# A change to a kernel

A Trainium2 kernel in Tile for eight cores. Each change is traced through the code before it is run; then its result is given, and at the end why.

## The reference

~~~python
import jax, jax.numpy as jnp
from jax import lax
import numpy as np
D_MODEL = 1024
BATCH = 1
SEQ = 1024
DEPTH = 1
N_Q_HEADS = 8
N_KV_HEADS = 2
HEAD_DIM = 64
Q_GROUP = N_Q_HEADS // N_KV_HEADS
ATT_WIDTH = N_Q_HEADS * HEAD_DIM
KV_WIDTH = N_KV_HEADS * HEAD_DIM
WINDOW = 128
ATT_BLOCK = 128
SGU_WIDTH = D_MODEL // 2
SGU_GROUPS = 8
SGU_GROUP_DIM = SGU_WIDTH // SGU_GROUPS
SGU_CHUNK = 128
N_BRANCHES = 2
IN_WIDTH = ATT_WIDTH + 2 * KV_WIDTH + 2 * SGU_WIDTH + N_BRANCHES * D_MODEL
D_FF = 256 * ((8 * D_MODEL // 3 + 255) // 256)
CONV_WIDTH = 3
NORM_EPS = 1e-6
NEG_INF = -1e30
kernel_name = "hybrid_gated_swa_sgu_convffn"
def rmsnorm(x, gain):
    xf = x.astype(jnp.float32)
    y = xf * lax.rsqrt(jnp.mean(xf * xf, axis=-1, keepdims=True) + NORM_EPS)
    return (y * gain.astype(jnp.float32)).astype(x.dtype)
def alibi_slopes():
    return jnp.exp2(-8.0 * (jnp.arange(N_Q_HEADS, dtype=jnp.float32) + 1.0) / N_Q_HEADS)
def sliding_window_attention(q, k, v, q_gain, k_gain, sinks):
    B, S, _ = q.shape
    nb = S // ATT_BLOCK
    q = rmsnorm(q.reshape(B, S, N_Q_HEADS, HEAD_DIM), q_gain)
    k = rmsnorm(k.reshape(B, S, N_KV_HEADS, HEAD_DIM), k_gain)
    v = v.reshape(B, S, N_KV_HEADS, HEAD_DIM)
    qb = q.reshape(B, nb, ATT_BLOCK, N_KV_HEADS, Q_GROUP, HEAD_DIM)
    def band(t):
        tp = jnp.pad(t, ((0, 0), (ATT_BLOCK, 0), (0, 0), (0, 0)))
        tp = tp.reshape(B, nb + 1, ATT_BLOCK, N_KV_HEADS, HEAD_DIM)
        return jnp.concatenate([tp[:, :-1], tp[:, 1:]], axis=2)
    kb, vb = band(k), band(v)
    scores = jnp.einsum('bnqhgd,bnkhd->bnhgqk', qb, kb,
                        preferred_element_type=jnp.float32) * (HEAD_DIM ** -0.5)
    qi = jnp.arange(ATT_BLOCK)[:, None]
    kj = jnp.arange(2 * ATT_BLOCK)[None, :]
    dist = qi + ATT_BLOCK - kj
    key_pos = jnp.arange(nb)[:, None] * ATT_BLOCK - ATT_BLOCK + kj
    valid = ((dist >= 0) & (dist < WINDOW))[None] & (key_pos >= 0)[:, None, :]
    slopes = alibi_slopes().reshape(N_KV_HEADS, Q_GROUP)
    alibi = -slopes[:, :, None, None] * dist.astype(jnp.float32)[None, None]
    scores = jnp.where(valid[None, :, None, None], scores + alibi[None, None], NEG_INF)
    sink = jnp.broadcast_to(
        sinks.astype(jnp.float32).reshape(1, 1, N_KV_HEADS, Q_GROUP, 1, 1),
        scores.shape[:-1] + (1,))
    probs = jax.nn.softmax(jnp.concatenate([scores, sink], axis=-1), axis=-1)[..., :-1]
    out = jnp.einsum('bnhgqk,bnkhd->bnqhgd', probs.astype(v.dtype), vb)
    return out.reshape(B, S, ATT_WIDTH)
def chunked_spatial_gating(u, v, sgu_gain, w_s, b_s):
    B, S, _ = u.shape
    nc = S // SGU_CHUNK
    u = jax.nn.gelu(u)
    v = rmsnorm(jax.nn.gelu(v), sgu_gain)
    vc = v.reshape(B, nc, SGU_CHUNK, SGU_GROUPS, SGU_GROUP_DIM)
    causal = jnp.tril(jnp.ones((SGU_CHUNK, SGU_CHUNK), dtype=bool))
    w = jnp.where(causal[None], w_s, 0)
    mixed = jnp.einsum('gij,bcjgd->bcigd', w, vc) + b_s.T[:, :, None]
    return u * mixed.reshape(B, S, SGU_WIDTH)
def conv_gated_mlp(h, w_up, conv_w, conv_b, w_down):
    S = h.shape[1]
    z = h @ w_up
    zp = jnp.pad(z, ((0, 0), (CONV_WIDTH - 1, 0), (0, 0)))
    zc = conv_b
    for tap in range(CONV_WIDTH):
        zc = zc + conv_w[tap] * zp[:, tap:tap + S]
    gate, val = jnp.split(zc, 2, axis=-1)
    return (jax.nn.silu(gate) * val) @ w_down
def setup_float32(seed: int = 0) -> dict:
    key = jax.random.key(0)
    ks = jax.random.split(key, 20)
    f32 = jnp.float32
    def nrm(k, shape, scale):
        return jax.random.normal(k, shape, f32) * scale
    return {
        "x": nrm(ks[0], (BATCH, SEQ, D_MODEL), 1.0),
        "mix_norm": 1.0 + nrm(ks[1], (DEPTH, D_MODEL), 0.05),
        "w_in": nrm(ks[2], (DEPTH, D_MODEL, IN_WIDTH), D_MODEL ** -0.5),
        "q_norm": 1.0 + nrm(ks[3], (DEPTH, HEAD_DIM), 0.05),
        "k_norm": 1.0 + nrm(ks[4], (DEPTH, HEAD_DIM), 0.05),
        "sinks": nrm(ks[5], (DEPTH, N_Q_HEADS), 0.5),
        "sgu_norm": 1.0 + nrm(ks[6], (DEPTH, SGU_WIDTH), 0.05),
        "w_s": nrm(ks[7], (DEPTH, SGU_GROUPS, SGU_CHUNK, SGU_CHUNK), SGU_CHUNK ** -0.5),
        "b_s": 1.0 + nrm(ks[8], (DEPTH, SGU_GROUPS, SGU_CHUNK), 0.1),
        "w_oa": nrm(ks[9], (DEPTH, ATT_WIDTH, D_MODEL), ATT_WIDTH ** -0.5),
        "w_ob": nrm(ks[10], (DEPTH, SGU_WIDTH, D_MODEL), SGU_WIDTH ** -0.5),
        "w_out": nrm(ks[11], (DEPTH, D_MODEL, D_MODEL), D_MODEL ** -0.5),
        "ffn_norm": 1.0 + nrm(ks[12], (DEPTH, D_MODEL), 0.05),
        "w_up": nrm(ks[13], (DEPTH, D_MODEL, 2 * D_FF), D_MODEL ** -0.5),
        "conv_w": nrm(ks[14], (DEPTH, CONV_WIDTH, 2 * D_FF), CONV_WIDTH ** -0.5),
        "conv_b": nrm(ks[15], (DEPTH, 2 * D_FF), 0.02),
        "w_down": nrm(ks[16], (DEPTH, D_FF, D_MODEL), D_FF ** -0.5),
    }
def reference_float32(x, mix_norm, w_in, q_norm, k_norm, sinks, sgu_norm, w_s, b_s,
              w_oa, w_ob, w_out, ffn_norm, w_up, conv_w, conv_b, w_down):
    splits = (ATT_WIDTH,
              ATT_WIDTH + KV_WIDTH,
              ATT_WIDTH + 2 * KV_WIDTH,
              ATT_WIDTH + 2 * KV_WIDTH + SGU_WIDTH,
              ATT_WIDTH + 2 * KV_WIDTH + 2 * SGU_WIDTH,
              ATT_WIDTH + 2 * KV_WIDTH + 2 * SGU_WIDTH + D_MODEL)
    for l in range(DEPTH):
        h = rmsnorm(x, mix_norm[l])
        proj = h @ w_in[l]
        q, k, v, su, sv, g_a, g_b = jnp.split(proj, splits, axis=-1)
        y_att = sliding_window_attention(q, k, v, q_norm[l], k_norm[l], sinks[l])
        y_sgu = chunked_spatial_gating(su, sv, sgu_norm[l], w_s[l], b_s[l])
        merged = (jax.nn.sigmoid(g_a) * (y_att @ w_oa[l])
                  + jax.nn.sigmoid(g_b) * (y_sgu @ w_ob[l]))
        x = x + merged @ w_out[l]
        x = x + conv_gated_mlp(rmsnorm(x, ffn_norm[l]), w_up[l], conv_w[l], conv_b[l], w_down[l])
    return x
_drawn_inputs = setup_float32
def setup_float32(seed=0):
    import zlib
    import numpy as np
    out = dict(_drawn_inputs(seed))
    spreads = {}
    factors = {'q_norm': 7.881, 'k_norm': 8.0, 'sinks': 200.0, 'sgu_norm': 4.398, 'conv_b': 4.12}
    for name, (base, spread) in spreads.items():
        noise = np.random.default_rng([zlib.crc32(name.encode()), seed]).standard_normal(out[name].shape)
        drawn = base * np.exp(spread * noise) if base else spread * noise
        out[name] = __import__('jax').numpy.asarray(drawn.astype(out[name].dtype))
    for name, factor in factors.items():
        out[name] = (out[name] * factor).astype(out[name].dtype)
    return out
def setup_inputs():
    return {k: jnp.asarray(v).astype(jnp.bfloat16) for k, v in setup_float32(0).items()}
def reference(**inputs):
    out = reference_float32(**{k: v.astype(jnp.float32) for k, v in inputs.items()})
    return jax.tree.map(lambda v: v.astype(jnp.bfloat16), out)
~~~

## The kernel

This version passes the check below. Lines that stand in the diff are not repeated here, as marked.

~~~python
import numpy as np
import ml_dtypes
from concourse import bass, mybir
from concourse.kernels.custom_comms.operand import get_peer_info
from concourse.libnrt import ArmIdentity
G = [list(range(8))]
ARMS = [ArmIdentity(k, n=128) for k in range(128)]
PA = {a.logical: a.pa for a in ARMS}
BF = mybir.dt.bfloat16
F32 = mybir.dt.float32
A = mybir.AluOpType
AF = mybir.ActivationFunctionType
# ... lines 13 to 18 stand in the diff
    shape[dim] = n
    return ap.broadcast_to(shape)
def input_shard_spec():
    return {}
def _consts():
    bf = ml_dtypes.bfloat16
    i = np.arange(128)
    m_own = (i[:, None] <= i[None, :]).astype(np.float32)
    big = np.concatenate([np.eye(128), m_own, 1.0 - m_own], 1)
    slopes = 2.0 ** -(np.arange(8) + 1.0)
    feat = np.zeros((8, 128, 22))
    for c in range(8):
        for b in range(2):
            for h in range(4):
                s = slopes[c % 2 * 4 + h]
                feat[c, :, (b * 4 + h) * 2] = -s * (b * 128 + i)
                feat[c, :, (b * 4 + h) * 2 + 1] = s
        for b in range(3):
            feat[c, :, 16 + b * 2] = 1.0
            feat[c, :, 17 + b * 2] = -1e30 if c < 2 and b == 0 else i + (b - 1) * 128.0
    mask = (i[None, :] <= i[:, None]).astype(np.int32)
    ind = np.zeros((4, 2, 128))
    for g in range(4):
        ind[g, g // 2, (g % 2) * 64:(g % 2) * 64 + 64] = 1.0
    return big.astype(bf), feat.reshape(1024, 22).astype(bf), mask, ind.reshape(4, 256).astype(bf)
def kernel(tc, ins, outs):
    nc = tc.nc
    out = outs[0]
    big_h, feat_h, mask_h, ind_h = _consts()
    big_d = nc.inline_tensor(big_h, name="c_big")
    feat_d = nc.inline_tensor(feat_h, name="c_feat")
    mask_d = nc.inline_tensor(mask_h, name="c_mask")
    ind_d = nc.inline_tensor(ind_h, name="c_ind")
    x = ins["x"][0]
    w_in = ins["w_in"][0].rearrange("(a p) f -> p a f", p=128)
    w_oa = ins["w_oa"][0].rearrange("(a p) f -> p a f", p=128)
    w_ob = ins["w_ob"][0].rearrange("(a p) f -> p a f", p=128)
# ... lines 56 to 67 stand in the diff
    SYNC = mybir.DependencyInfo(mybir.DependencyClass.Sync, mybir.DependencyReason.SCHED_ONLY)
    with tc.sbuf_pool(name="sb", bufs=1) as sb, tc.sbuf_pool(name="wp", bufs=22) as wp, \
            tc.psum_pool(name="ps", bufs=8) as ps:
# ... lines 71 to 80 stand in the diff
        def ld_cols(src, off, dyn=None):
            t = wtile([128, 8, 256])
            sl = bass.ds(dyn + off, 256) if dyn is not None else slice(off, off + 256)
            for k in range(2):
# ... lines 85 to 90 stand in the diff
        nc.scalar.dma_start(out=big[:], in_=big_d[:, :])
        ident = big[:, 0:128]
# ... lines 93 to 103 stand in the diff
        mask = sb.tile([128, 128], mybir.dt.int32, name="mask")
# ... lines 105 to 113 stand in the diff
        nc.sync.dma_start(out=snk[:], in_=bc(ins["sinks"][:, bass.ds(half * 4, 4)], 0, 128))
        ld(xs[0][:], x[bass.ds(prv * 128, 128), :])
        win["sv"] = ld_cols(w_in, 1280, half * 256)
        wsr = sb.tile([128, 4, 128], BF, name="wsr")
        ld(wsr[:], ins["w_s"][0][bass.ds(half * 4, 4)].rearrange("g i j -> i g j"))
        sgg = sb.tile([128, 256], BF, name="sgg")
        nc.sync.dma_start(out=sgg[:], in_=bc(ins["sgu_norm"][:, bass.ds(half * 256, 256)], 0, 128))
# ... lines 121 to 129 stand in the diff
            t = wtile([128, 4, 512])
            for k, hs in enumerate((half, other)):
                ld(t[:, k * 2:k * 2 + 2, :], src[:, bass.ds(hs * 2, 2), bass.ds(half * 512, 512)])
            wab.append(t)
        wo = []
        for n in range(2):
            t = wtile([128, 4, 512])
            for k in range(2):
                ld(t[:, k * 2:k * 2 + 2, :], w_o[:, bass.ds(half * 4 + k * 2, 2), n * 512:(n + 1) * 512])
# ... lines 139 to 159 stand in the diff
        for j in range(6):
            k0, k1 = j * 2, min(j * 2 + 2, NFF)
            t = wtile([128, 2, 1024])
            for k in range(k0, k1):
                ld(t[:, k - k0:k - k0 + 1, :], w_dn[:, bass.ds(half * NFF + k, 1), :])
                wd[k] = t[:, k - k0, :]
        gsr = sb.tile([128, 2], F32, name="gsr")
        yl = sb.tile([128, 2, 2, 256], BF, name="yl")
        yr = sb.tile([128, 2, 2, 256], BF, name="yr")
        xr = sb.tile([128, 2, 512], BF, name="xr")
        hr = sb.tile([128, 8, 128], BF, name="hr")
        hal = sb.tile([128, 2, 16], BF, name="hal")
        dr = sb.tile([128, 2, 512], BF, name="dr")
        evs = [sb.tile([128, 8, b - a], BF, name=f"ev{i}") for i, (a, b) in enumerate(CH)]
# ... lines 174 to 179 stand in the diff
                n *= d
            nc.gpsimd.tensor_scalar(dst, src, eps, None, A.add)
            nc.gpsimd.tensor_tensor(dst, dst, nhalf[:, 0:n], A.pow)
        with tc.collective(replica_groups=G,
                           shared_outs=[gsr[:], yr[:, 0], yr[:, 1], xr[:, 0], xr[:, 1], hr[:], hal[:, 0], hal[:, 1], dr[:, 0], dr[:, 1]]
                           + [e[:] for e in evs],
                           sems=10 + len(CH)) as cc, \
                tc.manual_schedule(engines={E.PE, E.Activation, E.DVE, E.Pool, E.SP}):
            s_gs, s_ya, s_ys, s_x0, s_x1, s_h0, s_ho, s_hp, s_d0, s_d1 = cc.sems[0:10]
            s_o = cc.sems[10:]
            def send(arm, to, dst, src, sem):
                info = get_peer_info(arm.pa, PA[to])
                cc.remote_dma(dst, src, remote_sem=sem, pid=info.peer_pid,
                              routing_id=info.peer_routing_id, dma_engine_mask=info.peer_dma_mask)
            def inc(src, dst):
                return bin(get_peer_info(PA[src], PA[dst]).peer_dma_mask).count("1")
            def pair_send(dst, src, sem):
# ... lines 197 to 203 stand in the diff
                sq = sb.tile([128, 1024], BF, name="scr", tag="scr", bufs=2)
# ... lines 205 to 217 stand in the diff
                for hh in range(2):
                    pt = bank(BF, 512)
                    for a in range(4):
                        c = hh * 4 + a
                        nc.tensor.transpose(pt[:, a * 128:(a + 1) * 128], xn[:, c * 128:(c + 1) * 128], ident)
                    if hh == 0:
                        nc.vector.tensor_tensor(hx[:, 0:4, b, :], pt[:].rearrange("p (a t) -> p a t", a=4),
                                                bc(pv[:, 0:4].unsqueeze(2), 2, 128), A.mult)
# ... lines 226 to 231 stand in the diff
            stats(1)
            stats(2)
            normed(1)
# ... lines 235 to 271 stand in the diff
            kss = sb.tile([128, 3], F32, name="kss")
# ... lines 273 to 282 stand in the diff
                    nc.tensor.matmul(SV[:, b * 256:(b + 1) * 256], hx[:, k, 1 + b, :], win["sv"][:, k, :], start=k == 0, stop=k == 7)
            qT = sb.tile([66, 8, 128], BF, name="qT")
            for g in range(2):
                qTp = bank(BF, 512)
                for hh in range(4):
                    nc.tensor.transpose(qTp[0:66, hh * 128:(hh + 1) * 128], qa[:, g * 4 + hh, :], ident)
                nc.scalar.activation(qT[:, g * 4:g * 4 + 4, :].rearrange("p h t -> p (h t)"), qTp[0:66, :], AF.Identity, scale=qsc[:])
            kTp = bank(BF, 384)
            for j in range(3):
                nc.tensor.transpose(kTp[0:66, j * 128:(j + 1) * 128], ka[:, j, :], ident)
            kT = sb.tile([66, 3, 128], BF, name="kT")
            nc.scalar.copy(kT[:].rearrange("p j t -> p (j t)"), kTp[0:66, :])
            wT = sb.tile([128, 4, 128], BF, name="wT")
            wTp = bank(BF, 512)
            for g in range(4):
                nc.tensor.transpose(wTp[:, g * 128:(g + 1) * 128], wsr[:, g, :], ident)
            nc.vector.tensor_tensor(wT[:], wTp[:].rearrange("p (g i) -> p g i", g=4), bc(m_own.unsqueeze(1), 1, 4), A.mult)
            tg = [sb.tile([128, 4, 256], F32, name=f"tg{s}") for s in range(2)]
            gps = {}
            def gates(s, c):
                gp = bank()
                for t in range(2):
                    for k in range(8):
                        nc.tensor.matmul(gp[:, t * 256:(t + 1) * 256], win["g", s, c][:, k, t * 128:(t + 1) * 128], hx[:, k, 1:3, :],
                                         start=k == 0, stop=k == 7)
                gps[s, c] = gp
            def gtanh(s, c):
                nc.scalar.activation(tg[s][:, c * 2:c * 2 + 2, :].rearrange("p c t -> p (c t)"), gps[s, c][:], AF.Tanh, scale=0.5)
            negm = sb.tile([128, 8], F32, name="negm")
            den = sb.tile([128, 8], F32, name="den")
            es = sb.tile([128, 8], F32, name="es")
            rec = sb.tile([128, 8], F32, name="rec")
            P = sb.tile([128, 8, 128], BF, name="P")
            sps = []
            for b in range(2):
                sp = bank()
                so = bank()
                sps.append((sp, so))
# ... lines 321 to 326 stand in the diff
                sp3 = sp[:].rearrange("p (h t) -> p h t", h=4)
# ... lines 328 to 340 stand in the diff
            gates(0, 0)
            gv = sb.tile([128, 2, 256], F32, name="gv")
            gss = sb.tile([128, 2], F32, name="gss")
            gsq = sb.tile([128, 2, 256], F32, name="scr", tag="scr", bufs=2)
            nc.scalar.activation(gv[:].rearrange("p b c -> p (b c)"), SV[:], AF.Gelu_apprx_tanh)
# ... lines 346 to 359 stand in the diff
            PT3 = PTp[:].rearrange("p (h t) -> p h t", h=8)
            for h in range(8):
                nc.tensor.transpose(PTp[:, h * 128:(h + 1) * 128], P[:, h, :], ident)
            for b in range(2):
# ... lines 364 to 371 stand in the diff
                    o = yp[par * 64:(par + 1) * 64, b * 256:(b + 1) * 256]
                    for j, pt in enumerate((PTv, PTo)):
                        nc.tensor.matmul(o, vb[:, b + j, :], pt[:, b * 4 + par:b * 4 + 4:2, :],
# ... lines 375 to 382 stand in the diff
            rstd(grs[:], grs[:], 512e-6)
            nc.gpsimd.tensor_scalar(grs[:], grs[:], 512.0 ** 0.5, None, A.mult)
            vn = sb.tile([128, 2, 256], BF, name="vn")
            for b in range(2):
                nc.vector.scalar_tensor_tensor(vn[:, b, :], gv[:, b, :], grs[:, b:b + 1], sgg[:], A.mult, A.mult)
            mp = bank()
            for t in range(2):
                nc.tensor.matmul(mp[:, t * 256:(t + 1) * 256], ind[:, t, :], bsp[:], start=t == 0, stop=False, skip_group_check=True)
            for t in range(2):
                for b in range(2):
                    for par in range(2):
                        g = t * 2 + par
                        nc.tensor.matmul(mp[par * 64:(par + 1) * 64, t * 256 + b * 128:t * 256 + (b + 1) * 128],
# ... lines 396 to 403 stand in the diff
                if not rem:
                    mm[s, c] = bank()
                yy = yr if rem else yl
                for t in range(2):
                    for k in range(2):
# ... lines 409 to 427 stand in the diff
                om = bank()
                for k in range(4):
                    nc.tensor.matmul(om[:], mT4[:, k, bass.ds(pother, 1), :], wo[n][:, k, :], start=k == 0, stop=k == 3)
                nc.scalar.copy(xsn[:, n], om[:])
                pair_send(xr[:, n], xsn[:, n], (s_x0, s_x1)[n])
            x2 = sb.tile([128, 1024], F32, name="x2")
            x2b = sb.tile([128, 1024], BF, name="x2b")
            s2 = sb.tile([128, 2], F32, name="s2")
            sq2 = sb.tile([128, 1024], BF, name="scr", tag="scr", bufs=2)
            ow = []
            for n in range(2):
                om = bank()
# ... lines 440 to 460 stand in the diff
                tp = bank()
                for t in range(4):
# ... lines 463 to 469 stand in the diff
            for arm in tc.SwitchCoreId(n=128, engines=[E.Pool]):
                L = arm.logical
                r = L % 8
                if r % 2 == 0:
                    send(arm, L + 1, hal[:, 1], hl[:], s_ho)
                    nc.gpsimd.tensor_copy(hal[:, 0], hl[:])
                elif r < 7:
                    send(arm, L + 1, hal[:, 1], hl[:], s_ho)
                    send(arm, L + 2, hal[:, 0], hl[:], s_hp)
                if r > 0:
                    cc.wait_inc(s_ho, inc(L - 1, L), acquire=[hal[:, 1]])
                if r > 1 and r % 2 == 1:
                    cc.wait_inc(s_hp, inc(L - 2, L), acquire=[hal[:, 0]])
# ... lines 483 to 488 stand in the diff
            zs = {}
            EARLY = 3
            def up_own(i):
# ... lines 492 to 498 stand in the diff
                        nc.tensor.matmul(zs[v, i][:, 0:132], wup_of[v, i][:, k, :], H[:, k, 0:132], start=k == 0, stop=k == 7)
            def up(i):
                for v in range(2):
                    zs[v, i] = bank()
                    for k in range(8):
                        nc.tensor.matmul(zs[v, i][:, 0:260], wup_of[v, i][:, k, :], H[:, k, :], start=k == 0, stop=k == 7)
            def conv(i):
# ... lines 506 to 523 stand in the diff
            for i in range(NFF):
                if i < EARLY:
                    up_rest(i)
                else:
                    up(i)
                cv = conv(i)
                if prev is not None:
                    glu(i - 1, prev)
                prev = cv
            glu(NFF - 1, prev)
            dsn = sb.tile([128, 2, 512], BF, name="dsn")
            ob = [bank(), bank()]
            for n in range(2):
                for k in range(NFF - 1):
                    nc.tensor.matmul(ob[n][:], gT[:, 0, k, :], wd[k][:, n * 512:(n + 1) * 512], start=k == 0, stop=False)
            for n in range(2):
                nc.tensor.matmul(ob[n][:], gT[:, 0, NFF - 1, :], wd[NFF - 1][:, n * 512:(n + 1) * 512], start=False, stop=True)
                nc.scalar.copy(dsn[:, n], ob[n][:])
                pair_send(dr[:, n], dsn[:, n], (s_d0, s_d1)[n])
            for n in range(2):
                cc.wait_inc((s_d0, s_d1)[n], 16, acquire=[dr[:, n]])
                nc.vector.tensor_tensor(x2[:, n * 512:(n + 1) * 512], x2[:, n * 512:(n + 1) * 512], dr[:, n], A.add)
            for ci, (a, b) in enumerate(CH):
                o = bank(F32, b - a)
                for k in range(NFF):
                    nc.tensor.matmul(o[:], gT[:, 1, k, :], wd[k][:, a:b], start=k == 0, stop=k == NFF - 1)
                yt = sb.tile([128, b - a], BF, name=f"yt{ci}")
                nc.vector.tensor_tensor(yt[:], o[:], x2[:, a:b], A.add)
                for arm in tc.SwitchCoreId(n=128, engines=[E.Pool, E.SP]):
                    L = arm.logical
                    r = L % 8
                    send(arm, L - r, evs[ci][:, r, :], yt[:], s_o[ci])
                    if r == 0:
                        cc.wait_inc(s_o[ci], sum(inc(L + j, L) for j in range(8)), acquire=[evs[ci][:]])
                        nc.sync.dma_start(out=out[0].rearrange("(r p) f -> p r f", r=8)[:, :, a:b], in_=evs[ci][:])
~~~

## The check

Each version is built for the chip and then run in the instruction-level simulator with its race detector on. The run must end, and the outputs must be finite and agree with the reference within bounds. A version can fail by a data race, a semaphore race, a deadlock, NaN or inf, wrong values, a read of memory that it has not written, or a refusal by the build. The simulator fills memory that was never written with NaN and refuses most reads of bytes that still belong to an earlier tile. Tile gives a tile its slot at its first write; tiles of one tag take their slots in the order in which the code first writes them, while other ready work may be reordered; a deadlock over slots is found when the kernel is built.

## Change 1, to the kernel above

~~~diff
--- before.py
+++ after.py
@@ -13,6 +13,7 @@
 AX = mybir.AxisListType
 NFF = 11
 LIM = 4
+NWARM = 12
 CH = [(0, 256), (256, 512), (512, 768), (768, 1024)]
 def bc(ap, dim, n):
     shape = list(ap.shape)
@@ -56,12 +57,6 @@
     w_o = ins["w_out"][0].rearrange("(a p) f -> p a f", p=128)
     w_up = ins["w_up"][0].rearrange("(a p) f -> p a f", p=128)
     w_dn = ins["w_down"][0].rearrange("(a p) f -> p a f", p=128)
-    pid = nc.sync.partition_id()
-    half = pid % 2
-    other = (half + 1) % 2
-    pair0 = (pid + 8 - half) % 8
-    pair1 = (pair0 + 1) % 8
-    prv = (pair0 + 7) % 8
     phalf = nc.tensor.partition_id() % 2
     pother = (phalf + 1) % 2
     E = mybir.EngineType
@@ -71,10 +66,10 @@
         def bank(dt=F32, n=512):
             return ps.tile([128, n], dt, name="bank", tag="bank")
         loads = []
-        def ld(out, in_):
+        def ld(out, in_, lim=LIM):
             i = nc.sync.dma_start(out=out, in_=in_)
-            if len(loads) >= LIM:
-                tc.add_manual_dep(i.ins, loads[-LIM].ins.name, SYNC, reason="bounded queue")
+            if len(loads) >= lim:
+                tc.add_manual_dep(i.ins, loads[-lim].ins.name, SYNC, reason="bounded queue")
             loads.append(i)
         def wtile(shape):
             return wp.tile(shape, BF, name="wchunk", tag="wchunk")
@@ -85,6 +80,14 @@
                 ld(t[:, k * 4:(k + 1) * 4, :], src[:, k * 4:(k + 1) * 4, sl])
             return t
         xs = [sb.tile([128, 1024], BF, name=f"x{b}") for b in range(3)]
+        win = {}
+        win["kv"] = ld_cols(w_in, 512)
+        pid = nc.sync.partition_id()
+        half = pid % 2
+        pair0 = (pid + 8 - half) % 8
+        pair1 = (pair0 + 1) % 8
+        prv = (pair0 + 7) % 8
+        other = (half + 1) % 2
         ld(xs[1][:], x[bass.ds(pair0 * 128, 128), :])
         ld(xs[2][:], x[bass.ds(pair1 * 128, 128), :])
         big = sb.tile([128, 384], BF, name="big")
@@ -93,11 +96,11 @@
         m_own = big[:, 128:256]
         m_prev = big[:, 256:384]
         prm0 = sb.tile([16, 128], BF, name="prm0")
-        prm = sb.tile([88, 128], BF, name="prm")
+        prm = sb.tile([NFF, 8, 128], BF, name="prm")
         nc.scalar.dma_start(out=prm0[0:8, :], in_=ins["mix_norm"][0].rearrange("(a f) -> a f", f=128))
         nc.scalar.dma_start(out=prm0[8:16, :], in_=ins["ffn_norm"][0].rearrange("(a f) -> a f", f=128))
-        cw = ins["conv_w"][0].rearrange("t (v h f) -> t v h f", v=2, h=2)
-        cb = ins["conv_b"][0].rearrange("(v h f) -> v h f", v=2, h=2)
+        cw = ins["conv_w"][0].rearrange("t (v h i f) -> (t v) h i f", v=2, h=2, f=128)
+        cb = ins["conv_b"][0].rearrange("(v h i f) -> v h i f", v=2, h=2, f=128)
         gqk = sb.tile([64, 2], BF, name="gqk")
         nc.scalar.dma_start(out=gqk[:, 0:1], in_=ins["q_norm"][0].rearrange("(d o) -> d o", o=1))
         nc.scalar.dma_start(out=gqk[:, 1:2], in_=ins["k_norm"][0].rearrange("(d o) -> d o", o=1))
@@ -105,9 +108,7 @@
         nc.scalar.dma_start(out=mask[:], in_=mask_d[:, :])
         ind = sb.tile([4, 2, 128], BF, name="ind")
         nc.scalar.dma_start(out=ind[:], in_=ind_d[:, :].rearrange("g (t c) -> g t c", t=2))
-        win = {}
         win["q"] = ld_cols(w_in, 0, half * 256)
-        win["kv"] = ld_cols(w_in, 512)
         feat = sb.tile([128, 22], BF, name="feat")
         nc.sync.dma_start(out=feat[:], in_=feat_d[bass.ds(pid * 128, 128), :])
         snk = sb.tile([128, 4], BF, name="snk")
@@ -121,9 +122,8 @@
         bsp = sb.tile([4, 2, 128], BF, name="bsp")
         for b in range(2):
             nc.sync.dma_start(out=bsp[:, b, :], in_=ins["b_s"][0][bass.ds(half * 4, 4), :])
-        win["g", 0, 0] = ld_cols(w_in, 1792, half * 512)
         win["su"] = ld_cols(w_in, 768, half * 256)
-        for s, c in ((0, 1), (1, 0), (1, 1)):
+        for s, c in ((0, 0), (0, 1), (1, 0), (1, 1)):
             win["g", s, c] = ld_cols(w_in, 1792 + s * 1024 + c * 256, half * 512)
         wab = []
         for src in (w_oa, w_ob):
@@ -139,21 +139,16 @@
             wo.append(t)
         xo = sb.tile([128, 1024], BF, name="xo")
         ld(xo[:], x[bass.ds(pid * 128, 128), :])
-        for t in range(3):
-            for v in range(2):
-                nc.sync.dma_start(out=prm[(t * 2 + v) * NFF:(t * 2 + v + 1) * NFF, :],
-                                  in_=cw[t, v][bass.ds(half, 1)].rearrange("o (i f) -> (o i) f", f=128))
-        for v in range(2):
-            nc.sync.dma_start(out=prm[(6 + v) * NFF:(7 + v) * NFF, :],
-                              in_=cb[v][bass.ds(half, 1)].rearrange("o (i f) -> (o i) f", f=128))
+        nc.sync.dma_start(out=prm[:, 0:6, :], in_=cw[:, bass.ds(half, 1)].rearrange("g o i f -> (o i) g f"))
+        nc.sync.dma_start(out=prm[:, 6:8, :], in_=cb[:, bass.ds(half, 1)].rearrange("g o i f -> (o i) g f"))
         wup_of = {}
         for j in range(6):
             nt = min(2, NFF - j * 2)
             for v in range(2):
                 t = wtile([128, 8, 256])
                 off = v * 2816 + j * 256
-                for k in range(2):
-                    ld(t[:, k * 4:k * 4 + 4, 0:128 * nt], w_up[:, k * 4:k * 4 + 4, bass.ds(half * 1408 + off, 128 * nt)])
+                for k in range(4):
+                    ld(t[:, k * 2:k * 2 + 2, 0:128 * nt], w_up[:, k * 2:k * 2 + 2, bass.ds(half * 1408 + off, 128 * nt)])
                 for i in range(nt):
                     wup_of[v, j * 2 + i] = t[:, :, i * 128:(i + 1) * 128]
         wd = {}
@@ -174,6 +169,11 @@
         nc.gpsimd.memset(hal[:], 0.0)
         nhalf = sb.tile([128, 8], F32, name="nhalf")
         nc.gpsimd.memset(nhalf[:], -0.5)
+        epsc = sb.tile([128, 2], F32, name="epsc")
+        nc.gpsimd.memset(epsc[:], 1e-6)
+        def lnexp(dst, src, scale, bias):
+            nc.scalar.activation(dst, src, AF.Ln, scale=scale, bias=bias)
+            nc.scalar.activation(dst, dst, AF.Exp, scale=-0.5)
         def rstd(dst, src, eps):
             n = 1
             for d in list(dst.shape)[1:]:
@@ -197,7 +197,7 @@
                 for arm in tc.SwitchCoreId(n=128, engines=[E.Pool]):
                     send(arm, arm.logical ^ 1, dst, src, sem)
             hx = sb.tile([128, 8, 3, 128], BF, name="hx")
-            pv = sb.tile([128, 104], F32, name="pv")
+            pv = sb.tile([128, 112], F32, name="pv")
             xns = {}
             def stats(b):
                 xt = xs[b]
@@ -205,13 +205,13 @@
                 ss = sb.tile([128, 2], F32, name=f"ss{b}")
                 nc.scalar.activation(sq[:, 0:512], xt[:, 0:512], AF.Square, accum_out=ss[:, 0:1])
                 nc.vector.scalar_tensor_tensor(sq[:, 512:1024], xt[:, 512:1024], 1.0, xt[:, 512:1024], A.mult, A.mult, accum_out=ss[:, 1:2])
+                nc.vector.tensor_scalar(ss[:, 1:2], ss[:, 1:2], 1.0 / 1024, 1e-6, A.mult, A.add)
                 r = sb.tile([128, 1], F32, name=f"r{b}")
-                nc.gpsimd.tensor_tensor(r[:], ss[:, 0:1], ss[:, 1:2], A.add)
-                rstd(r[:], r[:], 1024e-6)
+                lnexp(r[:], ss[:, 0:1], 1.0 / 1024, ss[:, 1:2])
                 xns[b] = r
             def normed(b):
                 xn = sb.tile([128, 1024], BF, name="xn", tag="xn", bufs=2)
-                nc.vector.tensor_scalar(xn[:], xs[b][:], xns[b][:], 32.0, A.mult, A.mult)
+                nc.vector.tensor_scalar(xn[:], xs[b][:], xns[b][:], None, A.mult)
                 xns[b] = xn
             def transp(b):
                 xn = xns[b]
@@ -226,6 +226,12 @@
                     else:
                         for a in range(4):
                             nc.scalar.activation(hx[:, 4 + a, b, :], pt[:, a * 128:(a + 1) * 128], AF.Identity, scale=pv[:, 4 + a:5 + a])
+            nc.scalar.preload_act_table_set("natural_log_exp_and_others")
+            wz = sb.tile([128, 512], BF, name="wz")
+            nc.gpsimd.memset(wz[:], 0.0)
+            wb = bank()
+            for i in range(NWARM):
+                nc.tensor.matmul(wb[:], wz[:, 0:128], wz[:], start=True, stop=True)
             pT = bank(BF, 128)
             nc.tensor.transpose(pT[:, 0:16], prm0[:], ident[0:16, 0:16])
             nc.vector.tensor_copy(pv[:, 0:16], pT[:, 0:16])
@@ -235,37 +241,40 @@
             normed(2)
             transp(1)
             transp(2)
-            QQ = bank()
-            for b in range(2):
-                for k in range(8):
-                    nc.tensor.matmul(QQ[:, b * 256:(b + 1) * 256], hx[:, k, 1 + b, :], win["q"][:, k, :], start=k == 0, stop=k == 7)
-            q4 = QQ[:].rearrange("p (h d) -> p h d", h=8)
             KV = bank()
             wkv = win["kv"][:].rearrange("p k (c h d) -> p k c h d", c=2, h=2)
             def kv(b):
                 for k in range(8):
                     nc.tensor.matmul(KV[:, b * 128:(b + 1) * 128], hx[:, k, b, :], wkv[:, k, :, bass.ds(phalf, 1), :], start=k == 0, stop=k == 7)
+            kv(1)
+            kv(2)
             stats(0)
             normed(0)
+            QQ = bank()
+            for b in range(2):
+                for k in range(8):
+                    nc.tensor.matmul(QQ[:, b * 256:(b + 1) * 256], hx[:, k, 1 + b, :], win["q"][:, k, :], start=k == 0, stop=k == 7)
+            q4 = QQ[:].rearrange("p (h d) -> p h d", h=8)
             qsq = sb.tile([128, 8, 64], F32, name="scr", tag="scr", bufs=2)
             qss = sb.tile([128, 8], F32, name="qss")
-            nc.scalar.activation(qsq[:], q4, AF.Square)
             transp(0)
-            kv(1)
-            kv(2)
             kv(0)
-            nc.vector.tensor_reduce(qss[:], qsq[:], AX.X, A.add)
-            qrs = sb.tile([128, 8], F32, name="qrs")
-            rstd(qrs[:], qss[:], 64e-6)
             qa = sb.tile([128, 8, 66], BF, name="qa")
             ka = sb.tile([128, 3, 66], BF, name="ka")
             nc.gpsimd.tensor_copy(qa[:, :, 64:66], feat[:, 0:16].rearrange("p (h e) -> p h e", h=8))
             nc.gpsimd.tensor_copy(ka[:, :, 64:66], feat[:, 16:22].rearrange("p (c e) -> p c e", c=3))
             qsc = sb.tile([66, 1], F32, name="qsc")
             nc.gpsimd.memset(qsc[:], 1.0)
-            nc.vector.scalar_tensor_tensor(qsc[0:64, :], gqk[:, 0:1], 8.0, gqk[:, 1:2], A.mult, A.mult)
+            nc.gpsimd.tensor_tensor(qsc[0:64, :], gqk[:, 0:1], gqk[:, 1:2], A.mult)
+            nc.gpsimd.tensor_scalar(qsc[0:64, :], qsc[0:64, :], 0.125, None, A.mult)
             snf = sb.tile([128, 4], F32, name="snf")
+            nsn = sb.tile([128, 4], F32, name="nsn")
             nc.gpsimd.tensor_copy(snf[:], snk[:])
+            nc.gpsimd.tensor_scalar(nsn[:], snk[:], -1.0, None, A.mult)
+            nc.scalar.activation(qsq[:], q4, AF.Square)
+            nc.vector.tensor_reduce(qss[:], qsq[:], AX.X, A.add)
+            qrs = sb.tile([128, 8], F32, name="qrs")
+            lnexp(qrs[:], qss[:], 1.0 / 64, epsc[:, 0:1])
             nc.vector.tensor_tensor(qa[:, :, 0:64], q4, bc(qrs[:].unsqueeze(2), 2, 64), A.mult)
             kv4 = KV[:, 0:384].rearrange("p (j c d) -> p j c d", j=3, c=2)
             ksq = sb.tile([128, 3, 64], F32, name="scr", tag="scr", bufs=2)
@@ -273,10 +282,10 @@
             nc.scalar.activation(ksq[:], kv4[:, :, 0, :], AF.Square)
             nc.vector.tensor_reduce(kss[:], ksq[:], AX.X, A.add)
             krs = sb.tile([128, 3], F32, name="krs")
-            rstd(krs[:], kss[:], 64e-6)
+            lnexp(krs[:], kss[:], 1.0 / 64, epsc[:, 0:1])
+            nc.vector.tensor_tensor(ka[:, :, 0:64], kv4[:, :, 0, :], bc(krs[:].unsqueeze(2), 2, 64), A.mult)
             vb = sb.tile([128, 3, 64], BF, name="vb")
             nc.scalar.copy(vb[:], kv4[:, :, 1, :])
-            nc.vector.tensor_tensor(ka[:, :, 0:64], kv4[:, :, 0, :], bc(krs[:].unsqueeze(2), 2, 64), A.mult)
             SV = bank()
             for b in range(2):
                 for k in range(8):
@@ -321,6 +330,11 @@
                 for hh in range(4):
                     nc.tensor.matmul(sp[:, hh * 128:(hh + 1) * 128], qT[:, b * 4 + hh, :], kT[:, b, :], start=True, stop=True)
                     nc.tensor.matmul(so[:, hh * 128:(hh + 1) * 128], qT[:, b * 4 + hh, :], kT[:, b + 1, :], start=True, stop=True)
+            UT = bank()
+            for t in range(2):
+                for k in range(8):
+                    nc.tensor.matmul(UT[:, t * 256:(t + 1) * 256], win["su"][:, k, t * 128:(t + 1) * 128], hx[:, k, 1:3, :],
+                                     start=k == 0, stop=k == 7)
             for b in range(2):
                 sp, so = sps[b]
                 hs = slice(b * 4, b * 4 + 4)
@@ -328,13 +342,14 @@
                 nc.vector.copy_predicated(sp3, bc(mask[:].unsqueeze(1), 1, 4), so[:].rearrange("p (h t) -> p h t", h=4))
                 mx = sb.tile([128, 4], F32, name=f"mx{b}")
                 nc.vector.tensor_reduce(mx[:], sp3, AX.X, A.max)
-                nc.vector.tensor_tensor(mx[:], mx[:], snf[:], A.max)
-                nc.vector.tensor_scalar(negm[:, hs], mx[:], -1.0, None, A.mult)
-                nc.vector.tensor_tensor(es[:, hs], snf[:], mx[:], A.subtract)
+                nc.vector.scalar_tensor_tensor(negm[:, hs], mx[:], -1.0, nsn[:], A.mult, A.min)
+                nc.vector.tensor_tensor(es[:, hs], snf[:], negm[:, hs], A.add)
                 for hh in range(4):
                     h = b * 4 + hh
                     nc.scalar.activation(P[:, h, :], sp[:, hh * 128:(hh + 1) * 128], AF.Exp, bias=negm[:, h:h + 1], accum_out=den[:, h:h + 1])
                 nc.scalar.activation(es[:, hs], es[:, hs], AF.Exp)
+            for b in range(2):
+                hs = slice(b * 4, b * 4 + 4)
                 nc.vector.tensor_tensor(den[:, hs], den[:, hs], es[:, hs], A.add)
                 nc.vector.reciprocal(rec[:, hs], den[:, hs])
                 nc.vector.tensor_tensor(P[:, hs, :], P[:, hs, :], bc(rec[:, hs].unsqueeze(2), 2, 128), A.mult)
@@ -346,14 +361,11 @@
             for b in range(2):
                 nc.scalar.activation(gsq[:, b, :], gv[:, b, :], AF.Square, accum_out=gss[:, b:b + 1])
             pair_send(gsr[:], gss[:], s_gs)
-            UT = bank()
-            for t in range(2):
-                for k in range(8):
-                    nc.tensor.matmul(UT[:, t * 256:(t + 1) * 256], win["su"][:, k, t * 128:(t + 1) * 128], hx[:, k, 1:3, :],
-                                     start=k == 0, stop=k == 7)
             uT = sb.tile([128, 512], BF, name="uT")
             nc.scalar.activation(uT[:], UT[:], AF.Gelu_apprx_tanh)
             gtanh(0, 0)
+            gates(0, 1)
+            gtanh(0, 1)
             PTp = bank(BF, 1024)
             PTo = sb.tile([128, 8, 128], BF, name="PTo")
             PTv = sb.tile([128, 8, 128], BF, name="PTv")
@@ -364,8 +376,8 @@
                 hs = slice(b * 4, b * 4 + 4)
                 nc.vector.tensor_tensor(PTo[:, hs], PT3[:, hs], bc(m_own.unsqueeze(1), 1, 4), A.mult)
                 nc.vector.tensor_tensor(PTv[:, hs], PT3[:, hs], bc(m_prev.unsqueeze(1), 1, 4), A.mult)
-            gates(0, 1)
-            gtanh(0, 1)
+            gates(1, 0)
+            gtanh(1, 0)
             yp = bank()
             for b in range(2):
                 for par in range(2):
@@ -375,8 +387,8 @@
                                          start=j == 0, stop=j == 1, skip_group_check=True)
             nc.vector.tensor_copy(yl[:, 0].rearrange("p t (b i) -> p b t i", b=2), yp[:].rearrange("p (b t i) -> p b t i", b=2, t=2))
             pair_send(yr[:, 0], yl[:, 0], s_ya)
-            gates(1, 0)
-            gtanh(1, 0)
+            gates(1, 1)
+            gtanh(1, 1)
             cc.wait_inc(s_gs, 16, acquire=[gsr[:]])
             grs = sb.tile([128, 2], F32, name="grs")
             nc.gpsimd.tensor_tensor(grs[:], gss[:], gsr[:], A.add)
@@ -396,8 +408,6 @@
                                          vn[:, b, g * 64:(g + 1) * 64], wT[:, g, :], start=False, stop=True, skip_group_check=True)
             nc.vector.tensor_tensor(yl[:, 1].rearrange("p t i -> p (t i)"), mp[:], uT[:], A.mult)
             pair_send(yr[:, 1], yl[:, 1], s_ys)
-            gates(1, 1)
-            gtanh(1, 1)
             mT = sb.tile([128, 4, 256], BF, name="mT")
             mm = {}
             def merge(s, c, rem):
@@ -409,19 +419,24 @@
                         nc.tensor.matmul(mm[s, c][:, t * 256:(t + 1) * 256],
                                          wab[s][:, rem * 2 + k, (c * 2 + t) * 128:(c * 2 + t + 1) * 128], yy[:, s, k, :],
                                          start=(not rem) and t == 0 and k == 0, stop=rem == 1 and k == 1, skip_group_check=True)
-            for s in range(2):
-                for c in range(2):
-                    merge(s, c, 0)
+            zz = {}
+            def gated(s, c):
+                z = sb.tile([128, 512], F32, name="mz", tag="mz", bufs=4)
+                nc.vector.scalar_tensor_tensor(z[:], tg[s][:, c * 2:c * 2 + 2, :].rearrange("p c t -> p (c t)"), 1.0, mm[s, c][:], A.add, A.mult)
+                zz[s, c] = z
+            for c in range(2):
+                merge(0, c, 0)
             cc.wait_inc(s_ya, 16, acquire=[yr[:, 0]])
+            for c in range(2):
+                merge(0, c, 1)
+                gated(0, c)
+            for c in range(2):
+                merge(1, c, 0)
             cc.wait_inc(s_ys, 16, acquire=[yr[:, 1]])
             for c in range(2):
-                part = []
-                for s in range(2):
-                    merge(s, c, 1)
-                    z = sb.tile([128, 512], F32, name="mz", tag="mz", bufs=3)
-                    nc.vector.scalar_tensor_tensor(z[:], tg[s][:, c * 2:c * 2 + 2, :].rearrange("p c t -> p (c t)"), 1.0, mm[s, c][:], A.add, A.mult)
-                    part.append(z)
-                nc.vector.tensor_tensor(mT[:, c * 2:c * 2 + 2, :].rearrange("p c t -> p (c t)"), part[0][:], part[1][:], A.add)
+                merge(1, c, 1)
+                gated(1, c)
+                nc.vector.tensor_tensor(mT[:, c * 2:c * 2 + 2, :].rearrange("p c t -> p (c t)"), zz[0, c][:], zz[1, c][:], A.add)
             mT4 = mT[:].rearrange("p k (b t) -> p k b t", b=2)
             xsn = sb.tile([128, 2, 512], BF, name="xsn")
             for n in range(2):
@@ -440,21 +455,27 @@
                 for k in range(4):
                     nc.tensor.matmul(om[:], mT4[:, k, bass.ds(phalf, 1), :], wo[n][:, k, :], start=k == 0, stop=k == 3)
                 ow.append(om)
+            nc.scalar.preload_act_table_set("abs_reciprocal_sqrt_and_small")
             cT = bank(BF, 128)
-            nc.tensor.transpose(cT[:, 0:88], prm[:], ident[0:88, 0:88])
-            nc.scalar.copy(pv[:, 16:104], cT[:, 0:88])
+            for g in range(8):
+                nc.tensor.transpose(cT[:, g * 12:g * 12 + NFF], prm[:, g, :], ident[0:NFF, 0:NFF])
+            nc.scalar.copy(pv[:, 16:112].rearrange('p (g i) -> p g i', g=8)[:, :, 0:NFF], cT[:, 0:96].rearrange('p (g i) -> p g i', g=8)[:, :, 0:NFF])
             for n in range(2):
                 sl = slice(n * 512, (n + 1) * 512)
                 cc.wait_inc((s_x0, s_x1)[n], 16, acquire=[xr[:, n]])
                 nc.vector.scalar_tensor_tensor(x2[:, sl], xr[:, n], 0.5, xo[:, sl], A.mult, A.add)
+            for n in range(2):
+                sl = slice(n * 512, (n + 1) * 512)
                 nc.vector.scalar_tensor_tensor(x2[:, sl], ow[n][:], 0.5, x2[:, sl], A.mult, A.add)
                 nc.scalar.activation(sq2[:, sl], x2[:, sl], AF.Square, accum_out=s2[:, n:n + 1])
+                if n == 0:
+                    nc.gpsimd.tensor_scalar(s2[:, 0:1], s2[:, 0:1], 1.0 / 1024, 1e-6, A.mult, A.add)
                 nc.vector.tensor_copy(x2b[:, sl], x2[:, sl])
             r2 = sb.tile([128, 1], F32, name="r2")
-            nc.gpsimd.tensor_tensor(r2[:], s2[:, 0:1], s2[:, 1:2], A.add)
-            rstd(r2[:], r2[:], 1024e-6)
+            nc.scalar.activation(r2[:], s2[:, 1:2], AF.Abs_reciprocal_sqrt, scale=1.0 / 1024, bias=s2[:, 0:1])
+            nc.scalar.preload_act_table_set("silu_and_others")
             dg = sb.tile([128, 128], BF, name="dg")
-            nc.vector.tensor_scalar(dg[:], ident, r2[:], 32.0, A.mult, A.mult)
+            nc.vector.tensor_scalar(dg[:], ident, r2[:], None, A.mult)
             H = sb.tile([128, 8, 260], BF, name="H")
             hs_ = sb.tile([128, 8, 128], BF, name="hsend")
             for n in range(2):
@@ -463,7 +484,6 @@
                     nc.tensor.matmul(tp[:, t * 128:(t + 1) * 128], x2b[:, (n * 4 + t) * 128:(n * 4 + t + 1) * 128], dg[:], start=True, stop=True)
                 nc.vector.tensor_tensor(hs_[:, n * 4:n * 4 + 4, :], tp[:].rearrange("p (a t) -> p a t", a=4),
                                         bc(pv[:, 8 + n * 4:12 + n * 4].unsqueeze(2), 2, 128), A.mult)
-                nc.scalar.copy(H[:, n * 4:n * 4 + 4, 132:260], hs_[:, n * 4:n * 4 + 4, :])
             pair_send(hr[:], hs_[:], s_h0)
             hl = sb.tile([128, 16], BF, name="hl")
             nc.gpsimd.tensor_copy(hl[:].rearrange("p (a t) -> p a t", a=8), hs_[:, :, 126:128])
@@ -483,6 +503,7 @@
             cc.wait_inc(s_h0, 16, acquire=[hr[:]])
             for s in range(2):
                 nc.vector.tensor_copy(H[:, :, s * 130:s * 130 + 2], hal[:, s].rearrange("p (a t) -> p a t", a=8))
+            nc.vector.tensor_copy(H[:, :, 132:260], hs_[:])
             nc.vector.tensor_copy(H[:, 0:4, 2:130], hr[:, 0:4, :])
             nc.scalar.copy(H[:, 4:8, 2:130], hr[:, 4:8, :])
             gT = sb.tile([128, 2, NFF, 128], BF, name="gT")
@@ -492,7 +513,7 @@
                 for v in range(2):
                     zs[v, i] = bank()
                     for k in range(8):
-                        nc.tensor.matmul(zs[v, i][:, 132:260], wup_of[v, i][:, k, :], H[:, k, 132:260], start=k == 0, stop=k == 7)
+                        nc.tensor.matmul(zs[v, i][:, 132:260], wup_of[v, i][:, k, :], hs_[:, k, :], start=k == 0, stop=k == 7)
             def up_rest(i):
                 for v in range(2):
                     for k in range(8):
@@ -506,18 +527,18 @@
                 cv = []
                 for v in range(2):
                     z = zs[v, i][:, 0:260].rearrange("p (s t) -> p s t", s=2)
-                    c = 16 + v * NFF + i
+                    c = 16 + v * 12 + i
                     t0 = sb.tile([128, 2, 128], F32, name=f"t0{v}", tag=f"t0{v}", bufs=3)
-                    nc.scalar.activation(t0[:], z[:, :, 2:130], AF.Identity, bias=pv[:, c + 6 * NFF:c + 6 * NFF + 1],
-                                         scale=pv[:, c + 4 * NFF:c + 4 * NFF + 1])
-                    nc.vector.scalar_tensor_tensor(t0[:], z[:, :, 1:129], pv[:, c + 2 * NFF:c + 2 * NFF + 1], t0[:], A.mult, A.add)
+                    nc.scalar.activation(t0[:], z[:, :, 2:130], AF.Identity, bias=pv[:, c + 72:c + 72 + 1],
+                                         scale=pv[:, c + 48:c + 48 + 1])
+                    nc.vector.scalar_tensor_tensor(t0[:], z[:, :, 1:129], pv[:, c + 24:c + 24 + 1], t0[:], A.mult, A.add)
                     nc.vector.scalar_tensor_tensor(t0[:], z[:, :, 0:128], pv[:, c:c + 1], t0[:], A.mult, A.add)
                     cv.append(t0)
                 return cv
             def glu(i, cv):
                 sg = sb.tile([128, 2, 128], F32, name="sg", tag="sg", bufs=2)
                 nc.scalar.activation(sg[:], cv[0][:], AF.Silu)
-                nc.vector.tensor_tensor(gT[:, :, i, :], sg[:], cv[1][:], A.mult)
+                nc.gpsimd.tensor_tensor(gT[:, :, i, :], sg[:], cv[1][:], A.mult)
             for i in range(EARLY):
                 up_own(i)
             prev = None
~~~

### Trace

1. Hunks in order.
 - `NWARM = 12`; partition-id code moved below the `kv` weight load; `ld` gains `lim`.
 - `prm` becomes `[NFF, 8, 128]`, loaded by two DMAs from regrouped `cw`, `cb`.
 - Load order: `win["kv"]` first, `win["su"]` before the gates, `w_up` in four pieces.
 - `epsc`, `lnexp`; `pv` widened to 112; `stats`, `normed`, q and k norms use Ln/Exp.
 - Table preload, warm-up matmuls into a bank `wb`; KV before QQ.
 - `nsn`, softmax rewritten; UT, gates, merges reordered; tag `mz` has 4 buffers.
 - `cT` becomes eight transposes; `r2` uses Abs_reciprocal_sqrt; `H` own half is copied later; `up_own` reads `hs_`; `glu` multiplies on Pool.

2. Weight slots: 22 in tag `wchunk`. Old order of writes: q, kv, sv, g00, su, g01, g10, g11, wab×2, wo×2, twelve `w_up`, six `w_dn`: 8+2+2+12+6 = 30. The new order is kv, q, sv, su, g00, g01, g10, g11, then the same. Tile 23 is the eleventh of the `w_up` group (8+4+10 = 22 before it), and it reuses q's slot, released after the QQ matmuls. Tiles 24 to 30 reuse kv, sv, su, g00, g01, g10, g11. All these are read before the up projection. Could a wait close a cycle? Tile 30 waits for `gates(1, 1)`, whose inputs are `hx` and g11, loaded much earlier on the same queue. `xo`, `prm` and `feat` do not depend on a slot. No cycle.

3. `prm` layout. `cw` is "(t v) h i f": `cw[:, ds(half,1)]` has shape [6, 1, 11, 128], rearranged to "(o i) g f" = [11, 6, 128]. The old slice took h and i×128 with f last: 2816 = 2·11·128, so the axes match. Group g = t·2+v. `cb` gives [2, 1, 11, 128] to [11, 2, 128], groups 6 and 7. Grouping o (size 1) with i is a mergeable stride even with a dynamic offset. The innermost run is contiguous; SBUF dim 0 is the partitions. `cw` merges t and v: the t stride is 2·2816 and the v stride 2816, mergeable.

4. `cT`: eight transposes of `prm[:, g, :]`, [11, 128], by `ident[0:11, 0:11]`, into [128, 11] bf16 columns at g·12. Eleven is odd. The Trainium skill's PSUM page says a transpose of 2-byte elements writes pairs as 4-byte words and that an odd count zeroes the half-word after the last element. The word holds column g·12+11, the pad column, and g·12 is even, thus 4-byte aligned. So the zero lands in padding, before group g+1 starts at (g+1)·12. The copy reads only `[:, :, 0:NFF]`: 8×11 written columns. Group 7 spans 84 to 94, inside 128. `pv[:, 16:112]` is 96 wide. Reads: c = 16+v·12+i; +24, +48, +72 give groups t·2+v; bias group 6+v at 16+72+v·12+i, at most 16+72+12+10 = 110 < 112. Pad columns are never read.

5. `lnexp` in `stats`: the bias `ss[:, 1:2]` becomes sum/1024+1e-6, and Ln(scale·ss0+bias) is the mean square plus eps; Exp(-0.5·) is its rstd. `normed` multiplies by it alone, matching the dropped 32.0. The DVE rewrite of column 1 follows the accumulator write; Tile's tracked dependencies order it. The engines listed in `tc.manual_schedule` keep program order, and the old code relied on the same kind of RAW tracking between Activation accumulators and Pool. `bias=ss[:, 1:2]` is F32 [128, 1].

6. q norm: mean = qss/64+1e-6, rstd; old was (sum+64e-6)^-0.5 = rstd/8. So `qa` grows 8 times, and k too by 8. `qsc` was gq·8·gk; with old q/8 and k/8, product 8/64 = 1/8 = HEAD_DIM^-0.5. New: 0.125·gq·gk with full norms. Same. `qsc` rows 64 and 65 stay 1.0 from memset. `gqk` is bf16 and the Pool product is written to F32; Pool sees only SBUF. Pool instructions on partitions 0 to 63 follow a memset on the same partitions; each core works on its own 16.

7. `feat` bias enters at rows 64,65, unscaled on both sides, as before. `epsc[:, 0:1]` is memset on Pool before use, outside the collective section.

8. Warm-up: `wz` is fully memset, `wb` is a bank of 512 F32. Twelve matmuls with start and stop write 2 KiB, never read. A tile with no reader is released after its last write. Slots: eight banks. Order of first writes: wb, pT, transposes 1a,1b,2a,2b, KV, QQ, 0a,0b, SV, qTp×2, kTp, wTp, sps×4, UT, g00, PTp and so on. Does any allocation wait on a PE-later release?

9. Bank lifetimes, slots taken as oldest free. KV and QQ live until `vb`, `qa`. Tile 9 (0a) waits for wb, already released; 0b for pT. SV is eleventh, held until the Gelu into `gv`. Then qTp0, qTp1, kTp, wTp: each freed by an Activation or DVE copy. At the scores: SV + four sps = 5, plus UT = 6, gates(0,0) = 7. The Gelu of SV then frees one. `gates(0, 1)` is first written after: live are sps (until copies and Exp), UT, g00, SV. PE order places `gates(0,1)` needing slot 8, then PTp, which needs a freed bank: softmax Exp frees the sps, on Activation before `gtanh(0,0)`. PTp reads P, needing those softmaxes anyway. Consistent: no wait on later PE work.

10. Is there an Activation order cycle? Order: Exp of b0, es, Exp b1, es, Gelu SV, gsq, Gelu UT, gtanh(0,0), gtanh(0,1). PE: scores, UT, gates(0,0), then gates(0,1). All producers precede. `copy_predicated` on DVE feeds them; fine. Later: `gates(1,0)` after PTp; yp; gates(1,1); mp; merges mm×4. With `gtanh` each promptly after, at most PTp, yp, mp and two gates are live.

11. Softmax: negm = min(-mx, -snf) = -max(mx, snf). es = snf + negm. Both equal the old formulas. `den` is now added in a second loop, after both `accum_out` writes. The scalar operand in `scalar_tensor_tensor` is immediate; `mx` and `nsn` are [128, 4]. `nsn` comes from `snk`, whose DMA precedes.

12. Gates read `tg[s]`: written by `gtanh(s, c)` before `gated(s, c)`. `mz` needs zz[0,0], zz[0,1], zz[1,0], zz[1,1]: four allocations with four buffers, each F32 512, so 2 KiB more. `merge(s, c, 1)` follows `merge(s, c, 0)`; in each bank only the first matmul (not rem, t = 0, k = 0) has start, so `first_mm` cannot clear a neighbour. `cc.wait_inc(s_ya...)` precedes rem for s = 0; s_ys precedes s = 1.

13. Wait order on semaphores: s_gs, s_ya, s_ys, s_x0, s_x1 as before; sends s_gs, s_ya, s_ys likewise. Symmetric cores, each send before its own wait. No increment count changes.

14. x2 chain: the first loop sets both halves after both waits; the second adds `ow[n]`. s2[:,0:1] is rewritten by Pool as sum0/1024+1e-6, r2 = 1/sqrt(s2[1]/1024+s2[0]). `dg` multiplies by r2 alone. Table `abs_reciprocal_sqrt_and_small` must hold Square and the copy before it; the skill says cheap functions are fillers in every set, and that the back end inserts loads. `Identity` and `copy` also sit in `silu_and_others`.

15. Accuracy: Abs_reciprocal_sqrt is not among the functions the skill warns of by name, though Rsqrt is. bf16 bounds give room.

16. `H` own half: `nc.vector.tensor_copy(H[:, :, 132:260], hs_[:])` precedes `up`'s reads of `H`. `up_own` uses `hs_[:, k, :]`, [128, 128], into columns 132:260, and `up_rest` writes columns 0:132 of the same bank with `H[:, k, 0:132]`: its start clears bits for the finished own half only, which no later matmul accumulates. `H` columns 130:132 come from s = 1 halo and 2:130 from `hr`. Fully written.

17. `glu` on Pool: `sg`, `cv[1]` and `gT` are SBUF; Pool may do this. Pool later issues `pair_send`s in order. `gT` readers on PE wait cross-engine. Slot `t0` has 3 buffers: conv(i) precedes glu(i-1), so two live; release by Pool's read.

18. `ld(..., lim)` is never called with a new value, so `loads[-4]` holds. `pid` is defined before its first use, `xs[1]`; `other` before `wab`. Space: `prm` gains 8·256-256 = 1792 bytes, `wz` 1024, `mz` 2048, the rest small; the total is not formed here.

19. Weighing: algebra, slots and written columns all close. The riskiest new access is the odd-width transposes into `cT`, closed by the 12-column stride and the copy's `0:NFF`. Residual risk lies in the space total, not formed here, and in builder rules for the preloads. The forecast is a pass.

Verdict before the run: it passes the check (chance of passing: 77 in 100).

### Result

The version passed the check.

## Why change 1 passed

A near version gave wrong values:

~~~text
AssertionError: relative error 4.986378e-01 > 2e-2
assert 0.4986377512878351 < 0.02
~~~

From that version to this one:

~~~diff
--- before.py
+++ after.py
@@ -198,5 +198,5 @@
                     send(arm, arm.logical ^ 1, dst, src, sem)
             hx = sb.tile([128, 8, 3, 128], BF, name="hx")
-            pv = sb.tile([128, 104], F32, name="pv")
+            pv = sb.tile([128, 112], F32, name="pv")
             xns = {}
             def stats(b):
@@ -460,5 +460,5 @@
             for g in range(8):
                 nc.tensor.transpose(cT[:, g * 12:g * 12 + NFF], prm[:, g, :], ident[0:NFF, 0:NFF])
-            nc.scalar.copy(pv[:, 16:104], cT[:, 0:88])
+            nc.scalar.copy(pv[:, 16:112].rearrange('p (g i) -> p g i', g=8)[:, :, 0:NFF], cT[:, 0:96].rearrange('p (g i) -> p g i', g=8)[:, :, 0:NFF])
             for n in range(2):
                 sl = slice(n * 512, (n + 1) * 512)
@@ -528,9 +528,9 @@
                 for v in range(2):
                     z = zs[v, i][:, 0:260].rearrange("p (s t) -> p s t", s=2)
-                    c = 16 + v * NFF + i
+                    c = 16 + v * 12 + i
                     t0 = sb.tile([128, 2, 128], F32, name=f"t0{v}", tag=f"t0{v}", bufs=3)
-                    nc.scalar.activation(t0[:], z[:, :, 2:130], AF.Identity, bias=pv[:, c + 6 * NFF:c + 6 * NFF + 1],
-                                         scale=pv[:, c + 4 * NFF:c + 4 * NFF + 1])
-                    nc.vector.scalar_tensor_tensor(t0[:], z[:, :, 1:129], pv[:, c + 2 * NFF:c + 2 * NFF + 1], t0[:], A.mult, A.add)
+                    nc.scalar.activation(t0[:], z[:, :, 2:130], AF.Identity, bias=pv[:, c + 72:c + 72 + 1],
+                                         scale=pv[:, c + 48:c + 48 + 1])
+                    nc.vector.scalar_tensor_tensor(t0[:], z[:, :, 1:129], pv[:, c + 24:c + 24 + 1], t0[:], A.mult, A.add)
                     nc.vector.scalar_tensor_tensor(t0[:], z[:, :, 0:128], pv[:, c:c + 1], t0[:], A.mult, A.add)
                     cv.append(t0)
~~~

The change loads `prm` as `[NFF, 8, 128]` and writes eight transposes at `cT[:, g * 12:g * 12 + NFF]`. The groups of coefficients then sit 12 columns apart, 11 used and one pad, and this is where the version could most easily have broken. Three lines agree on that stride: the copy takes `[:, :, 0:NFF]` of both 12-wide views, `pv` is 112 wide (16 + 96), and `conv` uses `c = 16 + v * 12 + i` with +24, +48, +72.

The near version kept the stride of 12 in `cT`, copied `cT[:, 0:88]` and read at 11. Only group 0 was right. The tap 1, gate half read began at `cT` column 22, index 10 of group 1, where group 2 begins at 24. The value half of tap 0 began at column 11, a pad. Group 7, columns 84 to 94, was cut at 88. Its relative error of 4.986378e-01 fits wrong convolution coefficients. The error is finite, which fits a zeroed pad.

What decides it comes from the code: here writer, copy and readers share one stride. The PSUM page of the Trainium skill says why 12 suits: a 2-byte transpose writes pairs as 4-byte words, and an odd count zeroes the next half-word. With 12 each group starts on an aligned word and the zero falls in the pad.

The trace in hindsight. The forecast was right. Step 4 decided it: it worked out the stride of 12, the pad, the 8 × 11 copied columns and the highest read, 110 < 112; the recount agrees.

Step 16 says the start "clears bits for the finished own half only"; the skill says the whole 2 KiB bank on the quadrants written. That stays harmless, since no later matmul accumulates onto columns 132:260. Step 10's "at most PTp, yp, mp and two gates are live" leaves out the four `mm` banks, which can also be live. Step 8 lists PTp straight after g00, but `gates(0, 1)` writes its bank between them, as step 9 has it. Step 5 calls the result of Ln the mean square plus eps; that is its argument. Step 14 puts both halves of `x2` "after both waits"; the first half follows only the count of its own `xr[:, 0]`, since it is written before the second `cc.wait_inc`. In step 17 Pool's read releases only `cv[1]`; `cv[0]` is read by the Silu on Activation. None of these changes the outcome.

Slot reuse by "oldest free" (9), Square as a filler of the preloaded set (14; the skill names only relu, copy, identity and abs) and "bf16 bounds give room" (15) were guesses. The pass settles the space, preload and accuracy doubts for the check; on a chip, not run.

To carry over. When a PSUM transpose is split into groups padded to an even stride, check that the copy's view of the transpose uses the padded stride, that the destination's width and every later column offset use the stride at which the copy writes, and that the pad columns are never read as coefficients.
